# A change to a kernel

A Trainium2 kernel in raw Bass. Each change is traced through the code before it is run; then its result is given, and at the end why.

## The inputs

From the reference program:

~~~python
D_MODEL = 1024
BATCH = 1
SEQ = 256
DEPTH = 4
CHUNK = 64
N_MIXERS = 3
EPS = 1e-6
D_FF = 4 * D_MODEL
MEM_LEN = 256
X_HEADS = 4
X_HEAD_DIM = 256
X_WIDTH = X_HEADS * X_HEAD_DIM
SSM_D_INNER = 2 * D_MODEL
SSM_HEAD_DIM = 64
SSM_HEADS = SSM_D_INNER // SSM_HEAD_DIM
SSM_GROUPS = 8
SSM_HPG = SSM_HEADS // SSM_GROUPS
SSM_STATE = 128
SSM_CONV = 4
SSM_BC = SSM_GROUPS * SSM_STATE
SSM_CONV_DIM = SSM_D_INNER + 2 * SSM_BC
SSM_IN = SSM_D_INNER + SSM_CONV_DIM + SSM_HEADS + X_WIDTH
DIFF_HEADS = 8
DIFF_HEAD_DIM = 64
DIFF_V_DIM = 2 * DIFF_HEAD_DIM
DIFF_QK = DIFF_HEADS * 2 * DIFF_HEAD_DIM
DIFF_WIDTH = DIFF_HEADS * DIFF_V_DIM
DIFF_IN = 2 * DIFF_QK + DIFF_WIDTH + X_WIDTH
Q_BLOCK = 128
SGU_BLOCK = 128
SGU_GROUPS = 8
SGU_WIDTH = D_MODEL
SGU_GROUP_DIM = SGU_WIDTH // SGU_GROUPS
SGU_IN = 2 * SGU_WIDTH + X_WIDTH
N_SSM = (DEPTH + 2) // 3
N_DIFF = (DEPTH + 1) // 3
N_SGU = DEPTH // 3
kernel_name = 'hybrid_streaming_encoder_trunk'
~~~

The reference program's inputs, by name, type and shape:

~~~text
x: float32 [1, 256, 1024]
mem: float32 [1, 256, 1024]
norm_mix: float32 [4, 1024]
norm_ffn: float32 [4, 1024]
mem_norm: float32 [1024]
w_mem_kv: float32 [4, 1024, 2048]
xq_norm: float32 [4, 256]
xk_norm: float32 [4, 256]
w_ff1: float32 [4, 1024, 4096]
w_ff2: float32 [4, 4096, 1024]
w_in_ssm: float32 [2, 1024, 7200]
ssm_conv_w: float32 [2, 4, 4096]
ssm_conv_b: float32 [2, 4096]
ssm_dt_bias: float32 [2, 32]
ssm_a_log: float32 [2, 32]
ssm_d: float32 [2, 32]
ssm_gate_norm: float32 [2, 2048]
w_out_ssm: float32 [2, 3072, 1024]
w_in_diff: float32 [1, 1024, 4096]
diff_q_norm: float32 [1, 64]
diff_k_norm: float32 [1, 64]
diff_lq1: float32 [1, 64]
diff_lk1: float32 [1, 64]
diff_lq2: float32 [1, 64]
diff_lk2: float32 [1, 64]
diff_sub_norm: float32 [1, 128]
w_out_diff: float32 [1, 2048, 1024]
w_in_sgu: float32 [1, 1024, 3072]
sgu_v_norm: float32 [1, 1024]
sgu_w_s: float32 [1, 8, 128, 128]
sgu_b_s: float32 [1, 8, 128]
w_out_sgu: float32 [1, 2048, 1024]
~~~

## The kernel

This version passes the check below. Parts that the changes do not touch are left out, as marked.

~~~python
import math
from contextlib import ExitStack
import numpy as np
import concourse.bass as bass
from concourse import mybir
F32 = mybir.dt.float32
F32R = mybir.dt.float32r
I32 = mybir.dt.int32
ALU = mybir.AluOpType
ACT = mybir.ActivationFunctionType
AX = mybir.AxisListType
P = 128
D, SEQ, DEPTH, DFF = 1024, 256, 4, 4096
MEM = 256
TT = SEQ // P
XH, XD = 4, 256
DIN, SH, SG, SHD, SN, TAPS = 2048, 32, 8, 64, 128, 4
HPG = SH // SG
# ... lines 19 to 27 left out
RING = 4
AHEAD = 4
KIND = [i % 3 for i in range(DEPTH)]
# ... lines 31 to 40 left out
    _n += _w
NPC = _n
RW = {"dt_bias": 0, "a_log": 64, "ssm_d": 128, "lq1": 192, "lk1": 256, "lq2": 320, "lk2": 384}
NRW = 448
CN = {"ident": 0, "upto": 128, "after": 256, "dist": 384, "sgu_mask": 384 + 384}
NCN = CN["sgu_mask"] + 128
# ... lines 47 to 53 stand in the diff
    "x_add": (0, 1.5, 0), "sgu_sq": (1.2, 0, 0), "sgu_red": (0, 1.2, 0), "sgu_scale": (0, 1.0, 0), "sgu_mix": (0, 1.0, 0.86), "sgu_mask": (0, 1.2, 0),
}
LATE = 2.0
class Job:
    def __init__(self, plan, banks, act, dve):
        self.banks, self.readers = banks, (act, dve)
        self.done = self.act = self.dve = 0
        self.before = []
        for b in banks:
            old = plan.last.get(b)
            if old is not None and old not in self.before:
                assert old.is_read(), (b, len(plan.steps))
                self.before.append(old)
            plan.last[b] = self
    def is_read(self):
        return self.done and (self.act or not self.readers[0]) and (self.dve or not self.readers[1])
    def finish(self, plan):
        plan.n_jobs += 1
        self.done = plan.n_jobs
# ... lines 73 to 80 left out
class Plan:
    def __init__(self):
        self.steps, self.units, self.release = [], [], []
# ... lines 84 to 95 left out
    def step(self, kind, **kw):
        kw["kind"] = kind
        kw.setdefault("w", len(self.units))
        kw["low_later"] = self.low_later
        self.steps.append(kw)
        self.n[kind, "placed"] = self.n.get((kind, "placed"), 0) + 1
        a, d, p = COST.get(kind, (0, 0, 0))
        self.work(a, d, p)
        return kw
# ... lines 105 to 112 left out
        banks = (2 * self.pair, 2 * self.pair + 1)
        self.until(lambda: all(b not in self.last or self.last[b].is_read() for b in banks))
        return Job(self, banks, act, dve)
    def misc_job(self, act, dve, read=True):
        for _ in range(len(self.misc)):
            self.misc_at += 1
            bank = self.misc[self.misc_at % len(self.misc)]
            if bank not in self.last or self.last[bank].is_read():
                break
        job = Job(self, (bank,), act, dve)
        job.finish(self)
        if read:
            job.read_act(self)
            job.read_dve(self)
        return job
    def spawn(self, thread, delay=0):
        entry = [delay, thread, len(self.units), None]
        self.threads.append(entry)
        if delay == 0:
            self.advance(entry)
        return entry
# ... lines 134 to 161 left out
    def unit(self, form, src, weight, job, first, last, part, at=None, nf=0, then=None):
# ... lines 163 to 189 left out
        job = self.misc_job(True, True)
# ... lines 191 to 202 left out
        while self.turning in self.threads:
# ... lines 204 to 229 left out
        job = self.stream_job(True, True)
        self.block("nat", src, weight, col, job, lambda: self.row_norm(job, groups, r, dst, 4 * n, gain))
    def plain(self, form, src, weight, col, evac, **kw):
        job = self.stream_job(True, False)
# ... lines 234 to 254 left out
        job = self.misc_job(True, True, read=False)
# ... lines 256 to 271 left out
        job = self.misc_job(True, True)
# ... lines 273 to 280 left out
    def build(self):
        self.turning, self.ready, self.ready_at, self.v_act, self.x_halves = None, {}, {}, {}, (0, 0)
# ... lines 283 to 311 left out
        for i in range(DEPTH):
            kind, l = KIND[i], count[KIND[i]]
# ... lines 314 to 437 left out
    def ssm(self, i, l):
# ... lines 439 to 449 left out
        job = self.misc_job(False, True, read=False)
        job.done = 0
        self.n_jobs -= 1
        self.unit("dt", "hT", ("dt", l, 0), job, True, True, self.parts["hT"][3], then=lambda: self.spawn(self.dt_chain(i, l, job)))
        conv, xs_act, z_act = {}, {}, {}
        self.decay_act = None
        self.norm_ahead = True
        def silu(job, ft):
            yield 1, "conv"
            job.read_act(self)
            job.read_dve(self)
            self.step("conv", l=l, ft=ft, half=1, job=job)
            yield 2, "silu"
            conv[ft] = self.count("silu")
            self.step("silu", ft=ft, dve=job.dve)
            if ft < 16:
                yield 2 if ft == 4 else 1, "xs_turn"
                jobs = [self.misc_job(True, False) for _ in range(TT)]
                self.step("xs_turn", k=ft // 4, conv=conv[ft], jobs=jobs)
                xs_act[ft // 4] = jobs[-1].act
        def conv_block(ft):
            job = self.stream_job(True, True)
            def taps():
                if 0 < ft < 16:
                    self.until(lambda: ft // 4 - 1 in xs_act)
# ... lines 475 to 513 stand in the diff
                    yield 1
                self.step("ssd_o", g=g, n=n, h_act=jobs["H"].act, z_act=z_act[g // 2], job=self.misc_job(False, True))
                self.spawn(square(g), 1)
        def square(g):
            n = l * SG + g
            self.step("yg_square", g=g, n=n)
            if g in (3, 5, 7):
                self.spawn(group_norm({3: (0, 1, 2, 3), 5: (4, 5), 7: (6, 7)}[g]), 1)
            yield 1
        def group_norm(gs):
            n = self.count("gn")
            self.step("group_r", what=SSM, n=n, first=gs[0] * TT, count=len(gs) * TT, squares=("yg_sq", l * SG + gs[-1] + 1))
# ... lines 526 to 531 left out
        for what, k in (("bc", 16), ("bc", 24), ("xs", 0), ("z", 0), ("xs", 1), ("bc", 20), ("z", 1), ("bc", 28), ("q", 0), ("xs", 2), ("z", 2),
# ... lines 533 to 565 left out
        job = self.misc_job(True, False)
        self.step("decay", n=l + 1, job=job)
        self.decay_act = job.act
    def diff(self, i, l):
        w = ("w_in_diff", l)
        r = ("x", self.r_x)
        dv_act, o_act = {}, {}
# ... lines 573 to 599 left out
        def heads():
            for h in range(DH):
                while not self.turned(("dq", h // 4), ("dk", h // 4)) or h // 4 not in dv_act:
                    yield 1
                self.spawn(one(h))
                yield 4
# ... lines 606 to 683 left out
def bass_trunk(nc, A, out):
    plan = Plan()
    steps, NU = plan.steps, len(plan.units)
    ctx = ExitStack()
    with ctx:
        at = [-(-nc.sbuf_base // 64) * 64]
        def sb(name, shape, dt=F32, offset=None):
            size = -(-int(np.prod(shape[1:])) * (2 if dt == mybir.dt.bfloat16 else 4) // 32) * 32
            if offset is None:
                offset = at[0]
                at[0] += size
            return nc.alloc_sbuf_tensor_at(name, shape, dt, offset=offset)
# ... lines 696 to 701 left out
        o_act = here()
# ... lines 703 to 721 left out
        o_s2 = here()
# ... lines 723 to 730 left out
        assert here() <= nc.sbuf_usable_end, here() - nc.sbuf_usable_end
        bcT = sb("bcT", [P, 16, SEQ], F32, o_act)
        xs = sb("xs", [P, TT, DIN], F32, o_act + 24 * SEQ * 4)
        dqT = sb("dqT", [P, 8, SEQ], F32, o_act)
        dkT = sb("dkT", [P, 8, SEQ], F32, o_act + 8 * SEQ * 4)
        dv = sb("dv", [P, TT, D], F32, o_act + 24 * SEQ * 4)
# ... lines 737 to 744 stand in the diff
        rf = [sb("rf0", [P, 4 * SEQ], F32, o_s1), sb("rf1", [P, 4 * SEQ], F32, o_s2)]
# ... lines 746 to 754 stand in the diff
            assert cur[0] <= 272
            return st[:, cur[0] - n:cur[0]]
        ss_mem, ss_x, ss, ss_f = stat(4), stat(4), stat(2), stat(2)
        r_m, r_x, r_ff, r_m2, r_x2 = stat(2), stat(2), stat(2), stat(2), stat(2)
        ta, tb = stat(16), stat(16)
        ssn, r_nt = stat(16), stat(16)
# ... lines 761 to 764 left out
        expa, decay = stat(32), stat(64)
        dts = [xdt[:, 0, k // 4, 64 * (k % 4):64 * (k % 4) + 64] for k in range(8)]
        dt_keep = sb("dt_keep", [P, 128])
        dt_v, adt = dt_keep[:, 0:64], dt_keep[:, 64:128]
        dtT = sb("dtT", [P, SEQ], F32, o_s1)
        assert here() <= nc.sbuf_usable_end, here() - nc.sbuf_usable_end
        ps = ctx.enter_context(nc.psum_tensor("ps", [P, 8, 512], F32))
        def sem(name):
            return ctx.enter_context(nc.semaphore(name))
        raw_in = [sem(f"raw_in{s}") for s in range(RING)]
        w_hi, w_used = sem("w_hi"), sem("w_used")
        w_lo = [sem("w_lo_pool"), sem("w_lo_dve")]
# ... lines 777 to 782 stand in the diff
        act_chain, dve_chain = sem("act_chain"), sem("dve_chain")
        setup_done, expa_done = sem("setup_done"), sem("expa_done")
        sumsq, r_new, r_ffn_new, xn_new = sem("sumsq"), sem("r_new"), sem("r_ffn_new"), sem("xn_new")
# ... lines 786 to 792 stand in the diff
        sg_in, sg_w, sg_sq, sg_red, sg_v = sem("sg_in"), sem("sg_w"), sem("sg_sq"), sem("sg_red"), sem("sg_v")
        ready_sems = {"mem_in0": mem_in[0], "mem_in1": mem_in[1], "mem_in2": mem_in[2], "mem_in3": mem_in[3], "xn_new": xn_new, "mix_new": mix_new, "dve_free": dve_free}
        ident = consts[:, CN["ident"]:CN["ident"] + P]
        upto = consts[:, CN["upto"]:CN["upto"] + P]
        after = consts[:, CN["after"]:CN["after"] + P]
# ... lines 798 to 803 left out
        mem_cols = slice(PC["mem_norm"], PC["mem_norm"] + 8)
# ... lines 805 to 824 left out
        def _(sp):
# ... lines 826 to 828 left out
            def mem_part(m):
                c = slice(m * 2 * P, (m + 1) * 2 * P)
                sp.dma_start(mix[:, :, D + c.start:D + c.stop], m_in[:, :, c]).then_inc(mem_in[m], 16)
            def weights(u):
                sp.dma_start(raw[:, u % RING, :], A["wstream"][u]).then_inc(raw_in[u % RING], 16)
            g = mem_cols
            mem_part(0)
            sp.dma_start(raw[:, 0, 0:COLS], A["wstream"][0][:, 0:COLS]).then_inc(w0_in, 16)
            mem_part(1)
            sp.dma_start(raw[:, 0, COLS:UNIT], A["wstream"][0][:, COLS:UNIT]).then_inc(raw_in[0], 16)
# ... lines 839 to 842 left out
            weights(3)
            sp.dma_start(x[:, :, :], x_rows).then_inc(x_in, 16)
            sp.wait_ge(w_lo[plan.lo_on[0]], plan.lo_n[0])
            weights(RING)
            sp.dma_start(pc[:, 0:g.start], A["percol"][:, 0:g.start]).then_inc(pc_in, 16)
# ... lines 848 to 854 stand in the diff
            sp.wait_ge(dve_free, plan.x_halves[0])
            sp.dma_start(x_out[:, :, 0:half], x[:, :, 0:half]).then_inc(stored, 16)
            for t in range(TT):
                sp.wait_ge(tail_added, t + 1)
                sp.dma_start(x_out[:, t, half:D], x[:, t, half:D]).then_inc(stored, 16)
            sp.wait_ge(stored, 48)
        @block.gpsimd
        def _(pool):
            links = [0]
            low = [0]
            def link(ins):
                links[0] += 1
                ins.then_inc(pool_chain, 1)
                pool.wait_ge(pool_chain, links[0])
# ... lines 869 to 883 left out
            def over(a, groups, width):
                return a.unsqueeze(2).to_broadcast([P, groups, width])
            def heads(a, n=HPG):
                return a.rearrange("p (h c) -> p h c", h=n)
# ... lines 888 to 900 left out
            for s in steps:
# ... lines 902 to 911 left out
                elif k == "norm_r":
# ... lines 913 to 917 left out
                    if s["r"]:
                        y2 = {"m": r_m2, "x": r_x2}[s["r"][0]]
                        total = heads(ssn[:, 0:n], TT)
                        link(pool.tensor_tensor(total, total, over(y2, TT, n // TT), ALU.mult))
                    rsqrt(r_nt[:, 0:n], ssn[:, 0:n], COLS // s["groups"]).then_inc(rn_new, 1)
                elif k == "dt_soft":
# ... lines 924 to 930 left out
                        link(pool.tensor_scalar(acc, acc, 1.0 / o, None, ALU.add))
                    link(pool.tensor_tensor(acc, acc, z, ALU.mult))
                    link(pool.tensor_scalar(acc, acc, 2.0, None, ALU.mult))
                    link(pool.tensor_tensor(dt_v, acc, big, ALU.add))
                    pool.wait_ge(expa_done, s["expa"])
# ... lines 936 to 964 stand in the diff
                    d = rw[:, RW["ssm_d"] + SH * s["l"] + HPG * g:RW["ssm_d"] + SH * s["l"] + HPG * (g + 1)]
                    for b in range(TT):
                        c = xs[:, b, g * GW:(g + 1) * GW]
                        ins = pool.tensor_tensor(heads(c), heads(c), over(d, HPG, SHD), ALU.mult)
                    ins.then_inc(xdt_new, 1)
                elif k == "group_r":
                    pool.wait_ge({"yg_sq": yg_sq, "act_free": act_free, "sg_red": sg_red}[s["squares"][0]], s["squares"][1])
# ... lines 972 to 975 left out
        def _(pe):
            def banks_free(job):
                for b in job.before:
                    if b.act:
                        pe.wait_ge(act_free, b.act)
                    if b.dve:
                        pe.wait_ge(dve_free, b.dve)
            def split(job):
                pe.wait_ge(act_free, job.act)
                pe.wait_ge(dve_free, job.dve)
# ... lines 986 to 991 left out
            for s in steps:
# ... lines 993 to 1069 left out
                elif k == "turn":
                    banks_free(s["job"])
                    pe.wait_ge(ready_sems[s["ready"][0]], s["ready"][1])
# ... lines 1073 to 1080 left out
                elif k == "nt_turn":
                    banks_free(s["job"])
                    pe.wait_ge(dve_free, s["nt"])
                    m, b = s["m"], s["job"].banks[0]
                    for f in range(2):
                        for t in range(TT):
                            mm = pe.transpose(ps[:, b, f * SEQ + t * P:f * SEQ + (t + 1) * P], nt[:, t, (2 * m + f) * P:(2 * m + f + 1) * P], ident)
                    mm.then_inc(job_done, 1)
                elif k == "dt_turn":
                    banks_free(s["job"])
                    pe.wait_ge(dve_free, s["dtT"])
                    for t in range(TT):
                        mm = pe.transpose(ps[:, s["job"].banks[0], t * SH:(t + 1) * SH], dtT[0:SH, t * P:(t + 1) * P], ident[0:SH, 0:SH])
                    mm.then_inc(job_done, 1)
                elif k == "decay":
                    banks_free(s["job"])
                    pe.wait_ge(consts_in, 16)
# ... lines 1098 to 1104 stand in the diff
                        banks_free(job)
                        for f in range(4):
                            mm = pe.transpose(ps[:, job.banks[0], f * P:(f + 1) * P], xsT[:, f, t * P:(t + 1) * P], ident)
                        mm.then_inc(job_done, 1)
# ... lines 1109 to 1122 stand in the diff
                        tok = slice(t * P, (t + 1) * P)
                        mm = pe.matmul(ps[:, jobs["C"].banks[0], tok], bcT[:, g, tok], bcT[:, 8 + g, tok], start=True, stop=True, skip_group_check=True)
# ... lines 1125 to 1131 stand in the diff
                    pe.wait_ge(xw_new, n + 1)
                    pe.wait_ge(act_free, s["bn"])
                    pe.matmul(ps[:, jobs["H"].banks[0], 0:GW], Bn[:, :], xw[:, :], start=True, stop=True).then_inc(job_done, 1)
                    for b in range(TT):
                        job = jobs["Y", b]
                        banks_free(job)
                        pe.wait_ge(m_new, 2 * n + b + 1)
                        for h in range(HPG):
                            c0 = h * P - (h % 2) * SHD
                            mm = pe.matmul(ps[:, job.banks[0], c0:c0 + P], E[:, b, h * P:(h + 1) * P],
                                           xdt[:, g % 2, b, (h // 2) * P:(h // 2 + 1) * P], start=True, stop=True, skip_group_check=True)
                        mm.then_inc(job_done, 1)
                elif k == "ssd_o":
                    g, job = s["g"], s["job"]
                    banks_free(job)
# ... lines 1147 to 1214 left out
        def _(act):
            links = [0]
            cast = [0]
            def link(ins):
                links[0] += 1
                ins.then_inc(act_chain, 1)
                act.wait_ge(act_chain, links[0])
            def cast_to(n):
                while cast[0] < min(n, NU):
                    u = cast[0]
                    act.wait_ge(raw_in[u % RING], 16 * (u // RING + 1))
                    if u >= RING:
                        kind, value = plan.release[u - RING]
                        act.wait_ge(w_used if kind == "used" else job_done, value)
                        act.wait_ge(w_lo[plan.lo_on[u - RING]], plan.lo_n[u - RING])
                    if u == 0:
                        act.activation(w_hi_t[:, 0, COLS:UNIT], raw[:, 0, COLS:UNIT], ACT.Copy).then_inc(w_hi, 1)
                    else:
                        act.activation(w_hi_t[:, u % RING, :], raw[:, u % RING, :], ACT.Copy).then_inc(w_hi, 1)
# ... lines 1234 to 1241 left out
            act.activation(junk[:, 0:P], ident, ACT.Copy).then_inc(act_chain, 1)
# ... lines 1243 to 1245 left out
            act.activation(w_hi_t[:, 0, 0:COLS], raw[:, 0, 0:COLS], ACT.Copy).then_inc(w_half, 1)
            act.wait_ge(gain_in, 16)
            for s in steps:
# ... lines 1249 to 1252 left out
                elif k == "sgu_load":
                    act.wait_ge(ff_lo, s["nf"])
                    act.dma_start(wsT[:, :, :], A["sgu_wT"]).then_inc(sg_in, 16)
                    act.dma_start(sgain[:, :], A["sgu_gain"].partition_broadcast(P)).then_inc(sg_in, 16)
                elif k == "lam":
                    act.wait_ge(setup_done, 2)
                    act.activation(lam, lam, ACT.Exp).then_inc(expa_done, 1)
                elif k == "expa":
                    act.wait_ge(rows_in, 16)
                    act.activation(expa[:, :], rw[:, RW["a_log"] + SH * s["l"]:RW["a_log"] + SH * (s["l"] + 1)], ACT.Exp).then_inc(expa_done, 1)
                elif k == "ssq":
# ... lines 1264 to 1267 left out
                    else:
# ... lines 1269 to 1272 left out
                        if s["x_dve"]:
                            act.wait_ge(dve_free, s["x_dve"])
# ... lines 1275 to 1281 left out
                elif k == "turn":
                    job, hi, g = s["job"], T[s["dst"]][0], gains(s)
                    b = job.banks[0]
                    act.wait_ge(job_done, job.done)
# ... lines 1286 to 1291 left out
                elif k == "nt_turn":
                    dst = {"kT": kT, "qT": qT, "dq": dqT, "dk": dkT}[s["dst"]]
                    act.wait_ge(job_done, s["job"].done)
# ... lines 1295 to 1303 left out
                elif k == "norm_sq":
                    job = s["job"]
                    act.wait_ge(job_done, job.done)
# ... lines 1307 to 1315 left out
                elif k == "evac":
# ... lines 1317 to 1321 left out
                    act.wait_ge(job_done, job.done)
# ... lines 1323 to 1325 left out
                elif k == "conv":
                    job, h = s["job"], s["half"]
                    dst = xsT if s["ft"] < 16 else bcT[:, s["ft"] - 16:s["ft"] - 12, :]
                    act.wait_ge(job_done, job.done)
                    for f in (2 * h, 2 * h + 1):
                        c = s["l"] * TAPS * 32 + 3 * 32 + s["ft"] + f
                        ins = act.activation(dst[:, f, :], ps[:, job.banks[h], (f % 2) * SEQ:(f % 2 + 1) * SEQ], ACT.Identity,
                                             bias=col("conv_b", s["l"] * 32 + s["ft"] + f), scale=col("conv_w", c))
                    ins.then_inc(act_free if h else conv_in, 1)
                elif k == "silu":
                    dst = xsT[:, :, :] if s["ft"] < 16 else bcT[:, s["ft"] - 16:s["ft"] - 12, :]
                    act.wait_ge(dve_free, s["dve"])
                    act.activation(dst, dst, ACT.Silu).then_inc(conv_out, 1)
                elif k == "dt_turn":
                    act.wait_ge(dt_abs, s["n"])
# ... lines 1341 to 1359 stand in the diff
                    act.activation(hst[:, :], ps[:, job.banks[0], 0:GW], ACT.Copy).then_inc(act_free, 1)
                elif k == "yg_square":
                    act.wait_ge(yg_new, s["n"] + 1)
                    for t in range(TT):
                        ins = act.activation(junk[:, 0:GW], mix[:, t, s["g"] * GW:(s["g"] + 1) * GW], ACT.Square,
# ... lines 1365 to 1367 left out
                    ins.then_inc(yg_sq, 1)
                    act.wait_ge(yg_sq, s["n"] + 1)
                elif k == "group_scale":
                    act.wait_ge(gr_new, s["gn"])
                    for t in range(TT):
                        m = mix[:, t, s["g"] * GW:(s["g"] + 1) * GW]
                        ins = act.activation(m, m, ACT.Copy, scale=r_y[:, TT * s["g"] + t:TT * s["g"] + t + 1])
# ... lines 1375 to 1384 left out
                elif k == "d_turn":
                    act.wait_ge(job_done, s["job"].done)
                    act.activation(daT[:, :], ps[:, s["job"].banks[0], 0:384], ACT.Copy).then_inc(act_free, 1)
                elif k == "d_av":
                    h, job = s["h"], s["job"]
                    act.wait_ge(job_done, job.done)
# ... lines 1391 to 1406 left out
                elif k == "x_exp":
                    n = s["n"]
                    act.wait_ge(dve_free, s["job"].dve)
# ... lines 1410 to 1414 left out
                elif k == "x_turn":
                    act.wait_ge(job_done, s["job"].done)
                    act.activation(xpT[:, s["n"] % 2, :], ps[:, s["job"].banks[0], :], ACT.Copy).then_inc(act_free, 1)
                elif k == "x_out":
                    act.wait_ge(job_done, s["job"].done)
                    t0 = CROSS0 + 2 * s["h"]
                    act.activation(act_hi[:, t0:t0 + 2, :].rearrange("p a b -> p (a b)"), ps[:, s["job"].banks[0], :], ACT.Copy).then_inc(act_free, 1)
                elif k == "relu2":
                    job, r = s["job"], rf[s["nf"] % 2]
                    act.wait_ge(job_done, job.done)
# ... lines 1425 to 1431 left out
                elif k == "ff_split":
                    act.wait_ge(ff_r, s["nf"])
                    t0 = 4 * s["b"] % 24
                    act.activation(act_hi[:, t0:t0 + 4, :].rearrange("p a b -> p (a b)"), rf[s["nf"] % 2][:, :], ACT.Copy).then_inc(ff_hi, 1)
            cast_to(NU)
        @block.vector
        def _(dve):
            links = [0]
            def link(ins):
                links[0] += 1
                ins.then_inc(dve_chain, 1)
                dve.wait_ge(dve_chain, links[0])
            def over(a, groups, width):
                return a.unsqueeze(2).to_broadcast([P, groups, width])
            def heads(a, n=HPG):
                return a.rearrange("p (h c) -> p h c", h=n)
            low = [0]
            def lo_to(n):
                while low[0] < min(n, NU):
                    u = low[0]
                    if u == 0:
                        dve.wait_ge(w_hi, 1)
                        dve.tensor_tensor(w_lo_t[:, 0, COLS:UNIT], raw[:, 0, COLS:UNIT], w_hi_t[:, 0, COLS:UNIT].bitcast(F32), ALU.subtract).then_inc(w_lo[1], 1)
# ... lines 1455 to 1461 left out
            dve.tensor_tensor(w_lo_t[:, 0, 0:COLS], raw[:, 0, 0:COLS], w_hi_t[:, 0, 0:COLS].bitcast(F32), ALU.subtract).then_inc(w0_lo, 1)
            dve.wait_ge(gain_in, 16)
            for s in steps:
# ... lines 1465 to 1476 left out
                elif k == "lam_dot":
                    dve.wait_ge(rows_in, 16)
                    for m in range(2):
                        a, b = RW["lq%d" % (m + 1)], RW["lk%d" % (m + 1)]
                        link(dve.tensor_tensor(rw[:, a:a + 64], rw[:, a:a + 64], rw[:, b:b + 64], ALU.mult))
                        dve.tensor_reduce(lam[:, m:m + 1], rw[:, a:a + 64], AX.X, ALU.add).then_inc(setup_done, 1)
# ... lines 1483 to 1492 left out
                elif k == "turn":
# ... lines 1494 to 1508 left out
                    ins.then_inc(dve_free, 1)
# ... lines 1510 to 1513 left out
                elif k == "norm_mul":
# ... lines 1515 to 1526 left out
                    ins.then_inc(dve_free, 1)
                elif k == "conv":
# ... lines 1529 to 1541 left out
                    if h:
                        ins.then_inc(dve_free, 1)
                elif k == "dt":
                    dve.wait_ge(job_done, s["job"].done)
                    dve.tensor_copy(dtT[0:SH, :], ps[0:SH, s["job"].banks[0], 0:SEQ]).then_inc(dve_free, 1)
                elif k == "dt_turn":
                    dve.wait_ge(rows_in, 16)
                    dve.wait_ge(job_done, s["job"].done)
                    raw_dt, acc, big = dts[0], dts[5], dts[6]
                    bias = rw[:, RW["dt_bias"] + SH * s["l"]:RW["dt_bias"] + SH * (s["l"] + 1)].unsqueeze(1).to_broadcast([P, TT, SH])
                    dve.tensor_tensor(heads(acc, TT), heads(ps[:, s["job"].banks[0], 0:2 * SH], TT), bias, ALU.add).then_inc(dve_free, 1)
                    dve.wait_ge(dve_free, s["job"].dve)
                    link(dve.tensor_scalar(big, acc, 0.0, None, ALU.max))
                    dve.scalar_tensor_tensor(out=raw_dt, in0=acc, scalar=-1.0, in1=acc, op0=ALU.mult, op1=ALU.max).then_inc(dt_abs, 1)
                elif k == "dt_soft":
# ... lines 1557 to 1559 left out
                elif k == "ssd_a":
                    jc = s["jobs"]["C"]
                    dve.wait_ge(job_done, jc.done)
                    dve.tensor_tensor(cbm[:, :, :], ps[:, jc.banks[0], 0:2 * P].rearrange("p (t c) -> p t c", t=TT),
                                      upto.unsqueeze(1).to_broadcast([P, TT, P]), ALU.mult).then_inc(dve_free, 1)
                elif k == "ssd_m":
                    g = s["g"]
                    dve.wait_ge(act_free, s["decay"])
                    dve.wait_ge(xdt_new, s["n"] + 1)
# ... lines 1569 to 1577 stand in the diff
                    g, jobs = s["g"], s["jobs"]
                    for b in range(TT):
                        c = xs[:, b, g * GW:(g + 1) * GW]
                        job = jobs["Y", b]
                        dve.wait_ge(job_done, job.done)
                        y = ps[:, job.banks[0], :].rearrange("p (h c) -> p h c", h=HPG)[:, :, 0:SHD]
                        dve.tensor_tensor(heads(c), y, heads(c), ALU.add).then_inc(dve_free, 1)
                        dve.wait_ge(dve_free, job.dve)
                elif k == "ssd_o":
                    g, job = s["g"], s["job"]
                    dve.wait_ge(job_done, job.done)
                    dve.tensor_tensor(heads(yo[:, :]), heads(ps[:, job.banks[0], 0:GW]),
                                      over(decay[:, SH + HPG * g:SH + HPG * (g + 1)], HPG, SHD), ALU.mult).then_inc(dve_free, 1)
                    dve.wait_ge(dve_free, job.dve)
                    c = xs[:, 1, g * GW:(g + 1) * GW]
# ... lines 1593 to 1597 left out
                    ins.then_inc(yg_new, 1)
# ... lines 1599 to 1605 left out
                elif k == "d_score":
                    h = s["h"]
                    dve.wait_ge(consts_in, 16)
                    for m, job in enumerate(s["jobs"]):
                        dve.wait_ge(job_done, job.done)
                        ins = dve.scalar_tensor_tensor(out=dS[:, h % 2, m, :], in0=dist, scalar=2.0 ** -(h + 1), in1=ps[:, job.banks[0], 0:384],
                                                       op0=ALU.mult, op1=ALU.add)
                        ins.then_inc(dve_free, 1)
                        dve.wait_ge(dve_free, job.dve)
# ... lines 1615 to 1633 left out
                elif k == "sgu_mask":
                    dve.wait_ge(consts_in, 16)
                    dve.wait_ge(sg_in, 32)
                    dve.tensor_tensor(wsT[:, :, :], wsT[:, :, :], sgu_mask.unsqueeze(1).to_broadcast([P, SGG, P]), ALU.mult).then_inc(sg_w, 1)
                elif k == "sgu_red":
# ... lines 1639 to 1641 left out
                    dve.tensor_reduce(ssy[:, 8 * nb:8 * nb + 8], heads(sq, 8), AX.X, ALU.add).then_inc(sg_red, 1)
# ... lines 1643 to 1651 left out
                elif k == "sgu_mix":
                    t, half, job = s["t"], s["half"], s["job"]
                    dve.wait_ge(act_free, s["u_act"])
                    dve.wait_ge(job_done, job.done)
# ... lines 1656 to 1660 left out
                    ins.then_inc(dve_free, 1)
                elif k == "x_score":
                    n = s["n"]
                    dve.wait_ge(job_done, s["job"].done)
                    q = 2 * (n % 2)
                    dve.tensor_reduce(xnb[:, q:q + 2], ps[:, s["job"].banks[0], :].rearrange("p (t m) -> p t m", t=TT), AX.X, ALU.max,
                                      negate=True).then_inc(dve_free, 1)
# ... lines 1668 to 1678 left out
                elif k == "x_out":
                    dve.wait_ge(act_free, s["job"].act)
                    t0 = CROSS0 + 2 * s["h"]
                    dve.tensor_tensor(act_lo[:, t0:t0 + 2, :].rearrange("p a b -> p (a b)"), ps[:, s["job"].banks[0], :],
                                      act_hi[:, t0:t0 + 2, :].rearrange("p a b -> p (a b)").bitcast(F32), ALU.subtract).then_inc(dve_free, 1)
                elif k == "relu2":
# ... lines 1685 to 1691 left out
                    ins.then_inc(dve_free, 1)
                    dve.wait_ge(dve_free, job.dve)
                    dve.scalar_tensor_tensor(out=r[:, :], in0=r[:, :], scalar=0.0, in1=r[:, :], op0=ALU.max, op1=ALU.mult).then_inc(ff_r, 1)
                elif k == "ff_split":
                    dve.wait_ge(ff_hi, s["nf"])
                    t0 = 4 * s["b"] % 24
                    dve.tensor_tensor(act_lo[:, t0:t0 + 4, :].rearrange("p a b -> p (a b)"), rf[s["nf"] % 2][:, :],
                                      act_hi[:, t0:t0 + 4, :].rearrange("p a b -> p (a b)").bitcast(F32), ALU.subtract).then_inc(ff_lo, 1)
                elif k == "x_add":
# ... lines 1701 to 1704 left out
                    if not tail:
                        dve.wait_ge(job_done, job.done)
                    for t in range(TT):
                        if tail and t == 0:
                            dve.wait_ge(tail_done, 1)
                        elif tail:
                            dve.wait_ge(job_done, job.done)
# ... lines 1712 to 1718 left out
                    if not tail:
                        ins.then_inc(dve_free, 1)
# ... lines 1721 to 1736 left out
def kernel(**inputs):
# ... lines 1738 to 1752 left out
    rows = np.concatenate([a[n].reshape(-1) for n in ("ssm_dt_bias", "ssm_a_log", "ssm_d", "diff_lq1", "diff_lk1", "diff_lq2", "diff_lk2")])
# ... lines 1754 to 1764 left out
~~~

## The check

Each version is built for the chip and then run in the instruction-level simulator with its race detector on. The run must end, and the outputs must be finite and agree with the reference within bounds. A version can fail by a data race, a semaphore race, a deadlock, NaN or inf, wrong values, a read of memory that it has not written, or a refusal by the build. The simulator fills memory that was never written with NaN and refuses most reads of bytes that still belong to an earlier tile.

## Change 1, to the kernel above

~~~diff
--- before.py
+++ after.py
@@ -47,7 +47,7 @@
 COST = {
     "turn": (0.85, 0.9, 0.45), "nt_turn": (0.85, 0, 0.45), "norm_sq": (1.9, 0, 0), "norm_red": (0, 1.2, 0), "norm_r": (0, 0, 0), "norm_mul": (0, 1.45, 0),
     "evac": (1.2, 0, 0), "conv": (1.0, 2.7, 0), "silu": (1.1, 0, 0), "xs_turn": (1.2, 0, 0.9), "dt": (0, 0.4, 0), "dt_turn": (0.3, 0.7, 0.2),
-    "dt_soft": (0, 0.8, 0), "decay": (0.3, 0, 0.4), "ssd_mv": (0, 0, 0), "ssd_xd": (0, 0, 0), "ssd_a": (1.5, 0.6, 2.25), "ssd_m": (0, 1.8, 0), "ssd_b": (0.4, 0.85, 2.15),
+    "dt_soft": (0, 0.8, 0), "decay": (0.3, 0, 0.4), "ssd_mv": (0, 0, 0), "ssd_xd": (0, 0, 0), "ssd_a": (1.5, 0.6, 0.55), "ssd_m": (0, 1.8, 0), "ssd_b": (0.4, 0.85, 2.15),
     "ssd_o": (0, 1.7, 0.43), "yg_square": (1.2, 0, 0), "group_scale": (0.8, 0, 0), "d_score": (0, 2.6, 1.3), "d_exp": (2.0, 0, 0), "d_norm": (0, 1.9, 0),
     "d_turn": (0.5, 0, 0.34), "d_av": (1.2, 0, 0.64), "o_scale": (0, 1.4, 0), "x_score": (0, 0.7, 1.72), "x_exp": (1.3, 0, 0), "x_norm": (0, 0.9, 0),
     "x_turn": (0.6, 0, 0.45), "x_out": (0.6, 0.7, 1.72), "relu2": (1.3, 2.6, 0), "ff_split": (1.06, 1.23, 0), "ssq": (1.5, 0, 0), "xn": (0, 1.5, 0),
@@ -475,39 +475,50 @@
                 self.step("conv", l=l, ft=ft, half=0, job=job, n=self.count("conv"))
                 self.spawn(silu(job, ft))
             self.block("feat", "hT", w, DIN + ft * P, job, taps)
-        def masked(g, done):
+        def rows(g):
             while self.decay_act is None:
                 yield 1
-            self.step("ssd_mv", g=g, l=l, n=l * SG + g, done=done)
-            ready["mv", g] = True
+            self.step("ssd_r", g=g, l=l, n=l * SG + g)
+            ready["r", g] = True
+        def gaps(g):
+            while ("r", g) not in ready:
+                yield 1
+            self.step("ssd_gap", g=g, l=l, n=l * SG + g, decay=self.decay_act)
+            ready["gap", g] = True
         def weighted(g):
-            while g // 2 not in xs_act or ("mv", g) not in ready or (g and ("xd", g - 1) not in ready):
+            while g // 2 not in xs_act or ("gap", g) not in ready or (g and ("xd", g - 1) not in ready):
                 yield 1
-            self.step("ssd_xd", g=g, l=l, n=l * SG + g, xs=xs_act[g // 2])
+            self.step("ssd_xd", g=g, l=l, n=l * SG + g, xs=xs_act[g // 2], done_y=ready["y", g - 2] if g > 1 else 0)
             ready["xd", g] = True
         ready = {}
         def groups():
-            yield from masked(0, 0)
+            yield from rows(0)
+            self.spawn(rows(1))
+            yield 2
+            yield from gaps(0)
             yield from weighted(0)
+            done_y = (0, 0)
             for g in range(SG):
                 n = l * SG + g
                 yield 1, "ssd_a"
-                while ("mv", g) not in ready or ("xd", g) not in ready or 16 + g // 4 * 4 not in conv or 24 + g // 4 * 4 not in conv:
+                while ("gap", g) not in ready or ("xd", g) not in ready or 16 + g // 4 * 4 not in conv or 24 + g // 4 * 4 not in conv:
                     yield 1
                 jobs = {}
-                jobs["S", 0] = self.misc_job(True, False)
                 jobs["C"] = self.misc_job(False, True)
                 jobs["B"] = self.misc_job(True, False)
-                jobs["S", 1] = self.misc_job(True, False)
-                self.step("ssd_a", g=g, l=l, n=n, conv=max(conv[16 + g // 4 * 4], conv[24 + g // 4 * 4]), jobs=jobs)
+                self.step("ssd_a", g=g, l=l, n=n, conv=max(conv[16 + g // 4 * 4], conv[24 + g // 4 * 4]), jobs=jobs, done_y=done_y)
                 if g + 1 < SG:
-                    self.spawn(masked(g + 1, jobs["S", 1].done))
+                    self.spawn(gaps(g + 1))
                     self.spawn(weighted(g + 1), 1)
+                if g + 2 < SG:
+                    self.spawn(rows(g + 2), 1)
                 yield 1, "ssd_m"
                 self.step("ssd_m", g=g, n=n, jobs=jobs, decay=self.decay_act)
                 yield 2, "ssd_b"
                 bn = jobs["B"].act
                 jobs = {q: self.misc_job(q == "H", q != "H") for q in ("H", ("Y", 0), ("Y", 1))}
+                done_y = (jobs["Y", 0].done, jobs["Y", 1].done)
+                ready["y", g] = done_y[1]
                 self.step("ssd_b", g=g, n=n, bn=bn, jobs=jobs)
                 yield 1, "ssd_o"
                 while g // 2 not in z_act:
@@ -737,8 +748,8 @@
         xp = sb("xp", [P, 2, 2 * SEQ], F32, o_hT)
         xpT = sb("xpT", [P, 2, 2 * SEQ], F32, o_hT + 4096)
         xsT = sb("xsT", [P, 4, SEQ], F32, o_s1)
-        mv_hi = sb("mv_hi", [P, TT, HPG * P], F32R, o_s2)
-        mv_lo = [sb("mv_lo0", [P, HPG * P], F32R, o_act + 22 * SEQ * 4), sb("mv_lo1", [P, HPG * P], F32R, o_act + (24 + 22) * SEQ * 4)]
+        gap = [[sb("gap00", [P, HPG * P], F32, o_s2), sb("gap01", [P, HPG * P], F32, o_s2 + 2048)],
+               [sb("gap10", [P, HPG * P], F32, o_act + 22 * SEQ * 4), sb("gap11", [P, HPG * P], F32, o_act + (24 + 22) * SEQ * 4)]]
         E = sb("E", [P, TT, HPG * P], F32, o_s2 + 4096)
         dS = sb("dS", [P, 2, 2, 384], F32, o_s2)
         daT = sb("daT", [P, 384], F32, o_s2 + 6144)
@@ -746,9 +757,9 @@
         wsT = sb("wsT", [P, SGG, P], F32, o_s1)
         sgain = sb("sgain", [P, D], F32, o_s2)
         o_free = o_rw + RW["lq1"] * 4
-        after_r = sb("after_r", [P, P], F32R, o_free)
-        adt_hi = sb("adt_hi", [P, 2 * SH], F32R, o_free + P * 4)
-        adt_lo = sb("adt_lo", [P, 2 * SH], F32, o_free + P * 4 + 2 * SH * 4)
+        csT = sb("csT", [P, P], F32, o_free)
+        cs = sb("cs", [P, TT * SH], F32, o_free + P * 4)
+        cs_rows = nc.dram_tensor("cs_rows", [2, TT * SH, P], F32, kind="Internal").ap()
         cur = [0]
         def stat(n):
             cur[0] += n
@@ -777,6 +788,7 @@
         job_done, act_free, dve_free = sem("job_done"), sem("act_free"), sem("dve_free")
         ident_in, gain_in, pc_in, consts_in, rows_in, x_in, stored = [sem(n) for n in ("ident_in", "gain_in", "pc_in", "consts_in", "rows_in", "x_in", "stored")]
         mem_in = [sem(f"mem_in{m}") for m in range(4)]
+        gap_in = [sem(f"gap_in{m}") for m in range(2)]
         zeros_in, w0_in, w_half, w0_lo = sem("zeros_in"), sem("w0_in"), sem("w_half"), sem("w0_lo")
         t0_hi, t0_lo = sem("t0_hi"), sem("t0_lo")
         tail_done, tail_added = sem("tail_done"), sem("tail_added")
@@ -786,7 +798,7 @@
         red_new, rn_new, pool_chain = sem("red_new"), sem("rn_new"), sem("pool_chain")
         conv_in, conv_out = sem("conv_in"), sem("conv_out")
         dt_abs, dt_exp, dt_den, adt_new = sem("dt_abs"), sem("dt_exp"), sem("dt_den"), sem("adt_new")
-        mv_new, m_new, xdt_new, xw_new, yg_new, yg_sq = [sem(n) for n in ("mv_new", "m_new", "xdt_new", "xw_new", "yg_new", "yg_sq")]
+        cs_out, gap_new, e_new, m_new, xdt_new, xw_new, yg_new, yg_sq = [sem(n) for n in ("cs_out", "gap_new", "e_new", "m_new", "xdt_new", "xw_new", "yg_new", "yg_sq")]
         gr_new, mix_new, x_pn = sem("gr_new"), sem("mix_new"), sem("x_pn")
         d_nb, d_p, d_a = sem("d_nb"), sem("d_p"), sem("d_a")
         ff_r, ff_hi, ff_lo = sem("ff_r"), sem("ff_hi"), sem("ff_lo")
@@ -848,7 +860,18 @@
             sp.dma_start(pc[:, g.stop:NPC], A["percol"][:, g.stop:NPC]).then_inc(pc_in, 16)
             sp.dma_start(rw[:, :], A["rows"].partition_broadcast(P)).then_inc(rows_in, 16)
             sp.dma_start(consts[:, P:], A["consts"][:, P:]).then_inc(consts_in, 16)
+            row_steps = [s for s in steps if s["kind"] == "ssd_r"]
             for u in range(RING + 1, NU):
+                while row_steps and row_steps[0]["w"] <= u - RING - 1:
+                    s = row_steps.pop(0)
+                    n = s["n"]
+                    sp.wait_ge(cs_out, 16 * (s["l"] + 1))
+                    if n > 1:
+                        sp.wait_ge(e_new, TT * (n - 1))
+                    for b in range(TT):
+                        r0 = b * SH + HPG * s["g"]
+                        r = cs_rows[s["l"], r0:r0 + HPG, :].rearrange("h c -> (h c)")
+                        sp.dma_start(gap[n % 2][b][:, :], r.partition_broadcast(P)).then_inc(gap_in[n % 2], 16)
                 sp.wait_ge(w_lo[plan.lo_on[u - RING]], plan.lo_n[u - RING])
                 weights(u)
             x_out = out.rearrange("a (t p) d -> p (a t) d", p=P)
@@ -936,29 +959,21 @@
                     ea = expa[:, :].unsqueeze(1).to_broadcast([P, TT, SH])
                     link(pool.tensor_tensor(heads(acc, TT), heads(dt_v, TT), ea, ALU.mult))
                     pool.tensor_scalar(adt, acc, -1.0, None, ALU.mult).then_inc(adt_new, 1)
-                elif k == "ssd_mv":
-                    g = s["g"]
-                    if g == 0:
-                        pool.wait_ge(consts_in, 16)
-                        pool.wait_ge(rows_in, 16)
-                        pool.wait_ge(setup_done, 2)
-                        pool.wait_ge(adt_new, s["l"] + 1)
-                        if s["l"] == 0:
-                            pool.tensor_copy(after_r[:, :], after)
-                        link(pool.tensor_copy(adt_hi[:, :], adt))
-                        link(pool.tensor_tensor(adt_lo[:, :], adt, adt_hi[:, :].bitcast(F32), ALU.subtract))
-                    else:
-                        pool.wait_ge(job_done, s["done"])
+                elif k == "ssd_gap":
+                    g, n = s["g"], s["n"]
+                    pool.wait_ge(act_free, s["decay"])
+                    pool.wait_ge(gap_in[n % 2], 32 * (n // 2 + 1))
                     for b in range(TT):
-                        c = slice(b * SH + HPG * g, b * SH + HPG * (g + 1))
-                        mask = upto.unsqueeze(1).to_broadcast([P, HPG, P])
-                        pool.tensor_tensor(heads(mv_hi[:, b, :]), mask, over(adt_hi[:, c].bitcast(F32), HPG, P), ALU.mult)
-                        ins = pool.tensor_tensor(heads(mv_lo[b][:, :]), mask, over(adt_lo[:, c], HPG, P), ALU.mult)
-                    ins.then_inc(mv_new, 1)
+                        for h in range(HPG):
+                            c, at_h = b * SH + HPG * g + h, gap[n % 2][b][:, h * P:(h + 1) * P]
+                            ins = pool.tensor_scalar(at_h, at_h, cs[:, c:c + 1], 0.0, ALU.subtract, ALU.min)
+                        ins.then_inc(gap_new, 1)
                 elif k == "ssd_xd":
                     g = s["g"]
                     pool.wait_ge(rows_in, 16)
                     pool.wait_ge(act_free, s["xs"])
+                    if s["done_y"]:
+                        pool.wait_ge(job_done, s["done_y"])
                     for b in range(TT):
                         a = dt_v[:, b * SH + HPG * g:b * SH + HPG * (g + 1)]
                         ins = pool.tensor_tensor(heads(xdt[:, g % 2, b, :]), heads(xs[:, b, g * GW:(g + 1) * GW]), over(a, HPG, SHD), ALU.mult)
@@ -1098,7 +1113,8 @@
                     pe.wait_ge(adt_new, s["n"])
                     b = s["job"].banks[0]
                     pe.matmul(ps[:, b, 0:SH], after, adt[:, 0:SH], start=True, stop=True)
-                    pe.matmul(ps[:, b, SH:2 * SH], upto, adt[:, SH:2 * SH], start=True, stop=True).then_inc(job_done, 1)
+                    pe.matmul(ps[:, b, SH:3 * SH], upto, adt, start=True, stop=True)
+                    pe.matmul(ps[0:TT * SH, b, P:2 * P], adt, upto, start=True, stop=True).then_inc(job_done, 1)
                 elif k == "xs_turn":
                     pe.wait_ge(conv_out, s["conv"])
                     for t, job in enumerate(s["jobs"]):
@@ -1109,14 +1125,6 @@
                 elif k == "ssd_a":
                     g, n = s["g"], s["n"]
                     jobs = s["jobs"]
-                    def decays(b):
-                        job = jobs["S", b]
-                        banks_free(job)
-                        o = ps[:, job.banks[0], :]
-                        pe.matmul(o, after_r[:, :], mv_hi[:, b, :], start=True, stop=False)
-                        pe.matmul(o, after_r[:, :], mv_lo[b][:, :], start=False, stop=True).then_inc(job_done, 1)
-                    pe.wait_ge(mv_new, n + 1)
-                    decays(0)
                     banks_free(jobs["C"])
                     pe.wait_ge(conv_out, s["conv"])
                     for t in range(TT):
@@ -1125,7 +1133,6 @@
                     mm.then_inc(job_done, 1)
                     banks_free(jobs["B"])
                     pe.transpose(ps[:, jobs["B"].banks[0], 0:P], bcT[:, g, 0:P], ident).then_inc(job_done, 1)
-                    decays(1)
                 elif k == "ssd_b":
                     g, n, jobs = s["g"], s["n"], s["jobs"]
                     banks_free(jobs["H"])
@@ -1341,19 +1348,27 @@
                     act.activation(dts[1], dts[0], ACT.Exp, scale=-1.0).then_inc(dt_exp, 1)
                 elif k == "decay":
                     act.wait_ge(job_done, s["job"].done)
-                    act.activation(decay[:, :], ps[:, s["job"].banks[0], 0:2 * SH], ACT.Exp).then_inc(act_free, 1)
+                    b = s["job"].banks[0]
+                    act.activation(decay[:, :].rearrange("p (a c) -> p a c", a=2), ps[:, b, 0:P].rearrange("p (a c) -> p a c", a=2)[:, :, 0:SH], ACT.Exp)
+                    act.wait_ge(setup_done, 2)
+                    act.activation(cs[:, :], ps[:, b, SH:3 * SH], ACT.Copy)
+                    act.activation(csT[0:TT * SH, :], ps[0:TT * SH, b, P:2 * P], ACT.Copy).then_inc(act_free, 1)
+                    act.wait_ge(act_free, s["job"].act)
+                    act.dma_start(cs_rows[s["n"] - 1], csT[0:TT * SH, :]).then_inc(cs_out, 16)
                 elif k == "xs_turn":
                     for t, job in enumerate(s["jobs"]):
                         act.wait_ge(job_done, job.done)
                         act.activation(xs[:, t, s["k"] * COLS:(s["k"] + 1) * COLS], ps[:, job.banks[0], :], ACT.Copy).then_inc(act_free, 1)
                 elif k == "ssd_a":
                     jobs = s["jobs"]
-                    act.wait_ge(job_done, jobs["S", 0].done)
-                    act.activation(E[:, 0, :], ps[:, jobs["S", 0].banks[0], :], ACT.Exp).then_inc(act_free, 1)
+                    n = s["n"]
+                    for b in range(TT):
+                        if s["done_y"][b]:
+                            act.wait_ge(job_done, s["done_y"][b])
+                        act.wait_ge(gap_new, TT * n + b + 1)
+                        act.activation(E[:, b, :], gap[n % 2][b][:, :], ACT.Exp).then_inc(e_new, 1)
                     act.wait_ge(job_done, jobs["B"].done)
                     act.activation(Bn[:, :], ps[:, jobs["B"].banks[0], 0:P], ACT.Copy).then_inc(act_free, 1)
-                    act.wait_ge(job_done, jobs["S", 1].done)
-                    act.activation(E[:, 1, :], ps[:, jobs["S", 1].banks[0], :], ACT.Exp).then_inc(act_free, 1)
                 elif k == "ssd_b":
                     job = s["jobs"]["H"]
                     act.wait_ge(job_done, job.done)
@@ -1569,9 +1584,8 @@
                     dve.tensor_tensor(heads(xw[:, :]), heads(xdt[:, g % 2, 0, :]), over(decay[:, HPG * g:HPG * (g + 1)], HPG, SHD), ALU.mult)\
                         .then_inc(xw_new, 1)
                     for b in range(TT):
-                        jc, js = s["jobs"]["C"], s["jobs"]["S", b]
-                        dve.wait_ge(dve_free, jc.dve)
-                        dve.wait_ge(act_free, js.act)
+                        dve.wait_ge(dve_free, s["jobs"]["C"].dve)
+                        dve.wait_ge(e_new, TT * s["n"] + b + 1)
                         dve.tensor_tensor(heads(E[:, b, :]), heads(E[:, b, :]), cbm[:, b, :].unsqueeze(1).to_broadcast([P, HPG, P]), ALU.mult)\
                             .then_inc(m_new, 1)
                 elif k == "ssd_b":
~~~

### Trace

1. The diff in order.
- COST: PE estimate of ssd_a falls to 0.55.
- Planner: `masked` becomes `rows` (ssd_r) and `gaps` (ssd_gap). The S jobs go; `done_y` and `ready["y", g]` are new.
- SBUF: mv_hi/mv_lo become gap00/01 (o_s2) and gap10/11 (o_act+22K, +46K). after_r/adt_hi/adt_lo become csT, cs. DRAM `cs_rows` is new.
- Semaphores: gap_in[2], cs_out, gap_new, e_new are new; mv_new goes.
- SP: row broadcasts are slotted between weight loads.
- Pool: ssd_mv becomes ssd_gap; ssd_xd gains a wait.
- PE: decay gets a wider matmul and a transposed one; `decays` goes.
- ACT: decay writes decay, cs, csT and a DMA; ssd_a exps come from gap.
- DVE: ssd_m waits on e_new.

2. Is the new arithmetic the same? The old sum used after (k>j) times upto (k<=i) times adt, so S[j,i] = cs[i]-cs[j]. Now `ps[:, b, SH:3 * SH]` = upto.T @ adt gives cs[token, 64 columns] in bank columns 32..95, and `ps[0:TT * SH, b, P:2 * P]` = adt.T @ upto gives 64 rows by 128 tokens. The gap tile is row value cs[i] minus per-partition cs[j], then min with 0. For i<j the min makes exp 1, and cbm already holds zero there through upto. Cancellation is an fp32 rounding of a 128-term sum, small. Values agree.

3. Does decay still take the right columns? The view (a=2, c=64)[:, :, 0:32] takes columns 0..31 (after, block 0) and 64..95. Columns 32..95 hold both blocks of upto@adt, so 64..95 is block 1, the old second half. Right. Three matmuls with start=True share a bank, but each is closed and nothing accumulates later; by the Trainium skill's PSUM page, start clears written bits and not data. The end column is 256, within 512.

4. csT and cs sit at o_free: 512+256 = 768 bytes, against 512+256+256 before. They lie over lq1..lq2. `act.wait_ge(setup_done, 2)` precedes both writes, and setup_done reaches 2 after the DVE's last reduce of those rows. Pool's ssd_mv carried that wait before. The DVE's lam_dot position is left out; its printed wait is only rows_in.

5. DRAM round trip. ACT waits on act_free at job.act (one increment, on the third activation; the skill calls ACT strict FIFO) before its DMA of csT. SP waits `cs_out` at 16 for l=0, 32 for l=1: one 16 per decay. Layer 1 overwrites csT only after ACT has waited on gap_new values that depend on those row DMAs, which depend on cs_out. Closed. Pool reads cs after act_free >= decay.

6. gap slots and counts. n=0: two DMAs, gap_in[0] reaches 32, wait 32*(0+1). n=1: gap_in[1] 32. n=2: SP first waits e_new >= 2, both exps of n=0; wait 64. n=7: e_new >= 12, exps through n=5; gap_in[1] 32*4=128. n=15: e_new >= 28, exps through 13; wait 256. The skill's DMA page warns of two DMAs in flight sharing a semaphore. Could n+2's completions fill n's count? No: e_new for n follows gap_new for n, which follows the full wait for n. The two DMAs within one n are waited on as a full 32.

7. gap_new and e_new rise by one per b: n=5, b=1 is 12, which ACT waits for as TT*5+2 and DVE likewise for e_new. Pool's tensor_scalar is in place, cs[:, c:c+1] subtracted then min 0.0, positional order as in the existing calls; all SBUF, legal on Pool. b=0 columns are c=4g+h, b=1 32+4g+h; SP's r0 = b*32+4g matches, and h*P matches "(h c)".

8. E overwrite. ACT writes E[:, b] for n while PE's Y matmuls of n-1 could read it. ACT waits `done_y[b]`, set from Y0, Y1 of the previous group. DVE's product into E precedes through m_new. For g=0 the pair is (0,0): group 7 of the previous ssm layer precedes the dt chain through x and hT. Closed.

9. xdt lost its cover: the old ssd_mv for g waited on S1.done of g-1, later in PE order than Y of g-2. The new `pool.wait_ge(job_done, s["done_y"])` uses ready["y", g-2]. weighted(g) is spawned after ssd_a(g-1) is placed; iteration g-2 stored the key at its ssd_b. So g=2 finds ready["y",0]. The DVE's xw read precedes Y by m_new in its queue.

10. Job numbering. Planned ssd_a jobs: C, then B. PE signals C then B. ACT does one act_free (Bn), matching the one act reader; DVE does one for C. Bn's overwrite follows B's transpose, itself behind H of the previous group in PE order.

11. Can SP block a weight something needs? The row step with w is popped at the first u >= w+5, with weights through w+4 issued. It needs only steps placed before it: decay, or ssd_a of n-2 (rows(g+2) is spawned after ssd_a(g)). If ACT casts to w+AHEAD = w+4 units, those are loaded. Can SP fail to reach the row? weights(w+4) needs the low part of unit w. gaps(0) comes a `yield 2` after rows(0); gaps(g+1) comes further yields after rows(g+1), so unit w stands ahead of it in the plan. The exact lo_to call lines are left out. After the last ssm layer, the feed-forward units keep u rising, so row steps are not stranded.

12. Region neighbours. gap00/01 fill o_s2..+4096 exactly, E starts at +4096. gap10 is 22K..24K, between bcT (ends 16K) and xs (24K). gap11 is 46K..48K, above xs (ends 40K). These are the old mv places. Later x_out writes to tiles 22/23 come from ACT after its own exp reads and behind its `job_done` wait, and from DVE after act_free. Earlier users precede decay through hT, and SP inherits this from cs_out.

13. Forecast: values, counts and slot reuse close. The riskiest new access is SP's DMA into gap[n % 2], closed by `sp.wait_ge(e_new, TT * (n - 1))`. The remaining risk is a cycle through SP's in-order weight stream, which the `u - RING - 1` placement appears to avoid. A pass is expected.

Verdict before the run: it passes the check (chance of passing: 80 in 100).

### Result

The version passed the check. It also gave the right result on a Trainium2 chip.

## Why change 1 passed

A near version failed with a data race:

~~~text
RaceCondition: Single-core race (core 0)
WRITE(xdt_67) without proper synchronization with prior op READ(xdt_67) which is DVE instruction #148, but this WRITE is only synchronized with DVE instructions through #137.
Prior Instruction I-18882 : DVE TensorTensor wait:S[xdt_new]>=2 out=[dt.float32@xw_68_set:[[256, 128], [1, 256]]] in=[dt.float32@xdt_67_set+512:[[1024, 128], [1, 256]], dt.float32@stats_65_set+201:[[272, 128], [1, 4], [0, 64]]] op=AluOpType.mult  update:S[xw_new]++1
[cut]
~~~

From that version to this one:

~~~diff
--- before.py
+++ after.py
@@ -489,5 +489,5 @@
             while g // 2 not in xs_act or ("gap", g) not in ready or (g and ("xd", g - 1) not in ready):
                 yield 1
-            self.step("ssd_xd", g=g, l=l, n=l * SG + g, xs=xs_act[g // 2])
+            self.step("ssd_xd", g=g, l=l, n=l * SG + g, xs=xs_act[g // 2], done_y=ready["y", g - 2] if g > 1 else 0)
             ready["xd", g] = True
         ready = {}
@@ -519,4 +519,5 @@
                 jobs = {q: self.misc_job(q == "H", q != "H") for q in ("H", ("Y", 0), ("Y", 1))}
                 done_y = (jobs["Y", 0].done, jobs["Y", 1].done)
+                ready["y", g] = done_y[1]
                 self.step("ssd_b", g=g, n=n, bn=bn, jobs=jobs)
                 yield 1, "ssd_o"
@@ -972,4 +973,6 @@
                     pool.wait_ge(rows_in, 16)
                     pool.wait_ge(act_free, s["xs"])
+                    if s["done_y"]:
+                        pool.wait_ge(job_done, s["done_y"])
                     for b in range(TT):
                         a = dt_v[:, b * SH + HPG * g:b * SH + HPG * (g + 1)]
~~~

The change removes the S jobs, and with them Pool's `pool.wait_ge(job_done, s["done"])` in ssd_mv. That wait named S1 of the previous group. In PE order it came after the H and Y matmuls two groups back, so it also guarded the two-slot `xdt`.

The new ssd_gap wait on `gap_in` guards only the gap tiles. Reuse of `xdt[:, g % 2]` is now ordered by `pool.wait_ge(job_done, s["done_y"])`, with `done_y=ready["y", g - 2]`. PE reaches Y1 of g-2 only after `pe.wait_ge(xw_new, n + 1)` and `m_new`, so this one wait covers both PE's reads and the DVE's xw read.

The near version lacks exactly that wait. Its message names a write of `xdt_67` unordered with DVE #148, which reads at offset +512 (slot 1, block 0) after `xdt_new>=2`, so for group 1. The next writer of slot 1 is ssd_xd of g=3, the likely WRITE, since the message cuts off its id.

The rule comes from the message: a write must be synchronized with earlier reads of the same bytes on another engine. The gap tiles are held separately by `sp.wait_ge(e_new, TT * (n - 1))`.

The trace in hindsight. The forecast was right. Step 9 decided it: it found that removing ssd_mv took away the cover of `xdt`, and closed this with `done_y`, including the DVE's xw read. PE's direct wait on `xw_new` closes that read as well.

The counts hold on recount: `e_new` 12 and `gap_in` 128 for n=7, 28 and 256 for n=15, and 768 bytes for csT and cs.

Step 11 rested on the left-out `cast_to` and `lo_to` call lines and guessed where units stand in the plan; the passing run settles that doubt about deadlock. Step 12 relied on the left-out CROSS0 for tiles 22/23, and on an unquoted chain through hT; the simulator reported no race there. The agreement with the reference settles the precision doubt of step 2 for these inputs.

To carry over. When a change deletes a producer step together with its semaphore wait, list every double-buffered tile that the wait also guarded on that engine. Then check that a new wait names a job later than all readers of the same slot two groups back, on every reading engine.
